# A change to a kernel

A Trainium2 kernel in Tile. Each change is traced through the code before it is run; then its result is given, and at the end why.

## The inputs

From the reference program:

~~~python
D_MODEL = 1024
BATCH = 1
SEQ = 512
DEPTH = 2
N_A_LAYERS = DEPTH // 2
N_B_LAYERS = DEPTH - N_A_LAYERS
Q_BLOCK = 128
NEG_INF = -1e30
NORM_EPS = 1e-6
NSA_HEADS = 16
NSA_GROUPS = 4
NSA_HPG = NSA_HEADS // NSA_GROUPS
NSA_DH = 64
CMP_BLOCK = 32
CMP_STRIDE = 16
CMP_HIDDEN = 256
SLC_BLOCK = 64
SLC_TOP = 16
WINDOW = 512
FORCE_SCORE = 1e4
NSA_IN_WIDTH = NSA_HEADS * NSA_DH + 6 * NSA_GROUPS * NSA_DH + 3 * NSA_HEADS
MLA_HEADS = 8
QK_NOPE = 128
QK_ROPE = 64
MLA_V = 128
Q_LORA = 384
KV_LORA = 256
ROPE_THETA = 10000.0
FFN_HIDDEN = -(-8 * D_MODEL // (3 * 256)) * 256
kernel_name = 'yoco_nsa_mla_hybrid'
_gather_bg = jax.vmap(jax.vmap(lambda src, idx: src[idx]))
~~~

## The kernel

This version passes the check below. Parts that the changes do not touch are left out, as marked.

~~~python
from contextlib import ExitStack
import numpy as np
import concourse.bass as bass
import concourse.tile as tile
from concourse import mybir
F32 = mybir.dt.float32
F32R = mybir.dt.float32r
AF = mybir.ActivationFunctionType
ALU = mybir.AluOpType
PSUM = bass.MemoryType.PSUM
P = 128
T = 512
NT = T // P
D = 1024
NC = D // P
# ... lines 16 to 18 left out
DH = 64
MH = 8
NOPE = 128
ROPE = 64
QL = 384
KVL = 256
# ... lines 25 to 27 left out
VECS = [("at", 8), ("f0", 8), ("f1", 8), ("kv", 8), ("ba", 8), ("kvc", 2), ("qa", 3), ("kn", 1), ("qn", 1),
# ... lines 29 to 37 left out
NSA_BANKS = {"S": ("x", 4), "acc": ("x", 4), "pt": ("pt", 3), "pv": ("pv", 1)}
# ... lines 39 to 47 left out
    def tile(self, shape, dtype, **kw):
        n = int(np.prod(shape[1:]))
        t = self.pool.tile([shape[0], -(-n // ALIGN) * ALIGN], dtype, **kw)[:, :n]
        if len(shape) == 2:
            return t
        names = "abcdef"[:len(shape) - 1]
        return t.rearrange(f"p ({' '.join(names)}) -> p {' '.join(names)}", **dict(zip(names, shape[1:])))
class Weights:
# ... lines 56 to 64 left out
    def raw(self, w, k0, nk, c0, n, gain=None, eng="dve"):
        ap = w[k0 * P:(k0 + nk) * P, c0:c0 + n].rearrange("(k p) n -> p k n", p=P)
        self.raws.append((ap, nk, n, None if gain is None else gain[:, k0:k0 + nk], eng))
        return len(self.raws) - 1
    def piece(self, key, r, k0, nk, c0, n):
        self.pieces.append((key, r, k0, nk, c0, n))
    def _dma(self):
        ap, nk, n, gain, eng = self.raws[self.n_dma]
        t = self.pool.tile([P, WRAW], F32, tag="wraw", name="wraw", bufs=RAW_BUFS)
        v = t[:, :nk * n].rearrange("p (k n) -> p k n", n=n)
# ... lines 75 to 78 left out
    def _rows(t, nk, n):
        m = -(-n // ALIGN) * ALIGN
        return t[:, :nk * m].rearrange("p (k n) -> p k n", n=m)[:, :, :n]
    def _high(self):
        nc = self.nc
        key, r, k0, nk, c0, n = self.pieces[self.n_high]
        gain = self.raws[r][3]
        while self.n_dma <= r:
            self._dma()
        src = self.raw_tiles[r][:, k0:k0 + nk, c0:c0 + n]
        h = self.pool.tile([P, WCONV], F32R, tag="wh", name="wh", bufs=HIGH_BUFS)
        hv = self._rows(h, nk, n)
        if gain is None:
            nc.scalar.copy(hv, src)
        else:
            for k in range(nk):
                nc.scalar.activation(hv[:, k], src[:, k], AF.Copy, scale=gain[:, k0 + k:k0 + k + 1])
        self.high[self.n_high] = (src, hv)
        self.n_high += 1
    def _low(self):
        nc = self.nc
        key, r, k0, nk, c0, n = self.pieces[self.n_low]
        gain, eng = self.raws[r][3], self.raws[r][4]
        src, hv = self.high.pop(self.n_low)
        l = self.pool.tile([P, WCONV], F32R, tag="wl", name="wl", bufs=LOW_BUFS)
        lv = self._rows(l, nk, n)
        if gain is None:
            e = nc.gpsimd if eng == "pool" else nc.vector
            e.tensor_tensor(lv, src, hv.bitcast(F32), op=ALU.subtract)
        else:
            for k in range(nk):
                nc.vector.scalar_tensor_tensor(lv[:, k], src[:, k], gain[:, k0 + k:k0 + k + 1], hv[:, k].bitcast(F32),
# ... lines 111 to 120 left out
    def look(self, high, low):
# ... lines 122 to 124 left out
        while self.n_low < min(self.n_take + low, self.n_high):
            self._low()
    def take(self, key, high=HIGH_AHEAD, low=LOW_AHEAD):
        i = self.n_take
        assert self.pieces[i][0] == key, (key, self.pieces[i])
        self.look(1 + min(high, 1), 1 + low)
        self.look(1 + high, 1 + low)
# ... lines 132 to 136 left out
def weave(main, fill):
    j = 0
    for i, f in enumerate(main):
        f()
        while j < len(fill) * (i + 1) // len(main):
# ... lines 142 to 145 left out
def in_order(entries):
    out, pos = [], 0
    for lag, f in entries:
        out.append((pos + lag, f))
        if lag == 0:
            pos += 1
    return [f for _, f in sorted(out, key=lambda e: e[0])]
def merge(a, b):
    pos = [(1.0 * (i + 0.5) / len(a), f) for i, f in enumerate(a)]
    pos += [(0.1 + 0.9 * (i + 0.5) / len(b), f) for i, f in enumerate(b)]
    return [f for _, f in sorted(pos, key=lambda e: e[0])]
class Kernel:
    def __init__(self, ctx, tc, a, out):
# ... lines 159 to 163 left out
        self.main = Aligned(ctx.enter_context(tc.tile_pool(name="main", bufs=1)))
        self.wp = Aligned(ctx.enter_context(tc.tile_pool(name="wp", bufs=1)))
        self.W = Weights(tc, self.wp)
# ... lines 167 to 179 left out
    def new_xhl(self, first):
        if first:
            x = self.main.tile([P, NC, T], F32R, tag="xT", name="xH")
            self.xH = [x[:, c] for c in range(NC)]
        else:
            x = [self.main.tile([P, 4, T], F32R, tag="xh" + n, name="xH") for n in "ab"]
            self.xH = [x[c // 4][:, c % 4] for c in range(NC)]
        x = self.main.tile([P, NC, T], F32R, tag="xl", name="xL")
# ... lines 188 to 207 left out
    def consts(self):
        nc, a = self.nc, self.a
        tmp = self.main.tile([P, T], F32, tag="ssq", name="idtmp")[:, :P]
# ... lines 211 to 231 left out
    def more_consts(self):
        nc, a, v = self.nc, self.a, self.v
        self.D0 = self.main.tile([P, T], F32, tag="dist", name="D0")
# ... lines 235 to 237 left out
        nc.scalar.dma_start(self.hs, a["c_hscale"])
        self.gk = []
        for nm in ("ks", "kw", "kc"):
            g = self.cst.tile([P, 1], F32, name="gq" + nm)
            nc.vector.tensor_scalar(g, v[nm], v["q"], -(DH ** -0.5), op0=ALU.mult, op1=ALU.mult)
            self.gk.append(g)
        self.g_qn = self.cst.tile([P, 1], F32, name="g_qn")
        nc.vector.tensor_scalar(self.g_qn, v["qn"], -((NOPE + ROPE) ** -0.5), None, op0=ALU.mult)
    UNITS = {"ksl": (1536, 256, "dve"), "vsl": (1792, 256, "dve"), "kc": (1024, 256, "pool"),
             "vc": (1280, 256, "pool"), "kw": (2048, 256, "dve"), "vwg": (2304, 304, "dve"),
             "q0": (0, 256, "dve"), "q1": (256, 256, "pool"), "q2": (512, 256, "pool"), "q3": (768, 256, "pool")}
    LEAD = ("ksl", "q0", "vwg")
    FILL = ("vsl", "kc", "q1", "w1k", "vc", "kw", "w1v", "q2", "q3")
    def plan(self):
        a, W = self.a, self.W
        w, wo = a["a_w_in"][0], a["a_w_out"][0]
        def kcols(key, w_, K, c0, n, eng="dve", ks=2, gain=None, step=4):
            for k0 in range(0, K, step):
                nk = min(step, K - k0)
                r = W.raw(w_, k0, nk, c0, n, gain, eng)
                for k in range(0, nk, ks):
                    W.piece(key, r, k, min(ks, nk - k), 0, n)
        for u in self.LEAD + self.FILL:
            if u in self.UNITS:
                c0, n, eng = self.UNITS[u]
                for _ in range(2 if u == "vwg" else 1):
                    kcols(u, w, NC, c0, n, eng, step=2 if u in ("ksl", "vwg") else 4)
            else:
                kcols(u, a[f"a_cmp_{u[2:]}_w1"][0], 16, 0, 256, "dve")
        for q in range(2):
            for dd in range(NC // 2):
                if q == 0 or dd > 1:
                    kcols(f"o{q}", wo[512 * q:512 * q + 512], 4, 256 * dd, 256, "pool" if q == 0 else "dve")
                elif dd == 0:
                    rr = [W.raw(wo[512:], 0, 4, 256 * e, 256, None, "dve") for e in range(2)]
                    for k in (0, 2):
                        for r in rr:
                            W.piece("o1", r, k, 2, 0, 256)
        def ffn(layer):
            wg, wd = a["ffn_w_gate_up"][layer], a["ffn_w_down"][layer]
            for jp in range(NFC // 2):
                for up in range(2):
                    kcols(f"gu{layer}", wg, NC, FF * up + 256 * jp, 256)
            for dp in range(D // 256):
# ... lines 282 to 295 stand in the diff
            for k in range(nk):
                W.piece(f"{key}{p}", r, k, 1, 0, n)
# ... lines 298 to 304 stand in the diff
        rr = [W.raw(wbo[512:], 0, 4, 256 * dd, 256, None, "dve") for dd in range(2)]
        for k in (0, 2):
            for r in rr:
                W.piece("bo1", r, k, 2, 0, 256)
        out(1, 2, 4, "dve")
        ffn(1)
    def begin_stage(self, first=False):
        self.new_xhl(first)
        self.ssq = self.main.tile([P, T], F32, name="ssq", tag="ssq")
    def finish_chunk(self, d, tmp, gain=None, tag=("qu", 2)):
        nc = self.nc
        x = self.xT(d)
        self.split(self.xH[d], self.xL[d], x, None if gain is None else gain[:, d:d + 1])
        if d == 0:
            nc.scalar.activation(self.ssq, x, AF.Square)
        else:
            sq = tmp.tile([P, T], F32, tag=tag[0], name="sq", bufs=tag[1])
            nc.scalar.activation(sq, x, AF.Square)
            nc.gpsimd.tensor_tensor(self.ssq, self.ssq, sq, op=ALU.add)
    def diagonals(self, out, ps, cols):
        nc = self.nc
        for c, cs in enumerate(cols):
            nc.vector.tensor_tensor_reduce(out=self.ssq[:, :P], in0=ps[:, cs], in1=self.ident, op0=ALU.mult, op1=ALU.add,
                                           scale=1.0, scalar=0.0, accum_out=out[:, c:c + 1])
    def row_ss(self, ps, tmp):
        nc = self.nc
        ms = tmp.tile([P, NT], F32, tag="ms", name="ms")
        self.mm(ps, self.ones, self.ssq, True, True)
        self.diagonals(ms, ps, [slice(t * P, (t + 1) * P) for t in range(NT)])
        nc.vector.tensor_scalar(ms, ms, 1.0 / D, EPS, op0=ALU.mult, op1=ALU.add)
        r = tmp.tile([P, NT], F32, tag="rcol", name="rcol")
        nc.gpsimd.tensor_tensor(r, ms, self.mhalf[:, :NT], op=ALU.pow)
        return ms, r
    def nsa(self):
        with ExitStack() as ctx:
            sb = self.pool(ctx, "nsa_sb")
            self.ps = self.pool(ctx, "nsa_ps", PSUM)
            self.kn = [sb.tile([P, NT, 256], F32, name=f"kn{br}") for br in range(2)]
            self.V = sb.tile([P, 2, NT, GROUPS, P], F32R, name="V")
            self.sg = sb.tile([P, NT, 48], F32, name="sg")
            self.E = sb.tile([P, NT], F32, name="E")
            self.KcH = sb.tile([P, P], F32R, name="KcH")
            self.KcL = sb.tile([DH, P], F32R, name="KcL")
            self.VC = sb.tile([P, GROUPS, P], F32R, name="VC")
# ... lines 349 to 355 left out
            self.pv = {}
# ... lines 357 to 361 left out
        tag, bufs = NSA_BANKS[kind]
        return self.ps.tile(list(shape), dtype, tag=tag, name=name, bufs=bufs)
    def o_parts(self, sb, g):
        if g not in self.parts:
            if g < SPLIT:
                x = self.main.tile([P, 2, 2, T], F32R, tag="xh" + "ab"[g], name="oHL")
# ... lines 368 to 389 left out
    def keys_feat(self, sb, br, g):
        nc = self.nc
        c = 32 * br
        tr = self.bank("pt", "trk")
        for t in range(NT):
            nc.tensor.transpose(tr[:DH, t * P:(t + 1) * P], self.kn[br][:, t, g * DH:(g + 1) * DH], self.ident)
        kh = sb.tile([P, T + 32], F32R, tag="kh", name="kh", bufs=3)[:, :T + c]
        kl = self.kls[self.n_kl % 3][:, :T + c]
        self.n_kl += 1
        gk = self.gk[br][:DH]
        for o in range(2):
            nc.scalar.activation(kh[64 * o:64 * o + 64, c:], tr[:DH], AF.Copy, scale=gk)
        nc.vector.scalar_tensor_tensor(kl[:DH, c:], tr[:DH], gk, kh[:DH, c:].bitcast(F32),
                                       op0=ALU.mult, op1=ALU.subtract)
        if br:
            nc.scalar.copy(kh[:, :c], self.KcH[:, 32 * g:32 * g + 32].bitcast(F32))
            nc.scalar.copy(kl[:DH, :c], self.KcL[:, 32 * g:32 * g + 32].bitcast(F32))
        self.kts[br, g] = (kh, kl)
    def score_pieces(self, sb, g, i, br):
# ... lines 409 to 412 left out
        st = {"tiles": []}
        def head(h):
# ... lines 415 to 425 left out
            S = []
            for lo, hi in zip(cuts, cuts[1:]):
                S.append(self.bank("S", "S"))
                self.mm(S[-1][:, :hi - lo], q, kh[:, lo:hi], True, False)
                self.mm(S[-1][:, :hi - lo], q, kl[:, lo:hi], False, True)
            sp = self.new_sp()
            m = 3e38
            parts = [(S[0][:, c0:c0 + w], 0, w)] if len(S) == 1 else [(S[0][:, c0:320], 0, 320 - c0),
                                                                    (S[1][:, :c0 + w - 320], 320 - c0, w)]
# ... lines 435 to 439 left out
            if br:
                nc.vector.tensor_tensor_reduce(out=st["c"][:, h], in0=S[0][:, :32], in1=self.Dc[:, i],
# ... lines 442 to 445 left out
            st["tiles"].append(sp)
# ... lines 447 to 454 left out
            sp = st["tiles"][h]
            nc.gpsimd.tensor_scalar(sp[:, :w], sp[:, :w], r, self.sg[:, i, c:c + 1], op0=ALU.mult, op1=ALU.mult)
            self.sps[g, i, br] = st["tiles"]
# ... lines 458 to 474 left out
    def value_pieces(self, sb, g, i, br):
# ... lines 476 to 496 left out
        def low(b):
            pt, ph, pl = st[b]
            nc.vector.tensor_tensor(pl, pt, ph.bitcast(F32), op=ALU.subtract)
        def product(b):
            if b == 0 and first:
                self.pv[g, i] = self.bank("pv", "pv")
            pv = self.pv[g, i]
# ... lines 504 to 507 left out
            if short:
                pv = pv[:DH]
                self.mm(pv, v[:, :DH], ph, start, False)
                self.mm(pv, v[:, DH:], ph, False, False)
                if cmp:
                    self.mm(pv, self.VC[:, g, :DH], st["c"], False, False)
                    self.mm(pv, self.VC[:, g, DH:], st["c"], False, False)
                self.mm(pv, v[:, :DH], pl, False, stop)
            else:
                self.mm(pv, v, ph, start, False)
                if cmp:
                    self.mm(pv, self.VC[:, g], st["c"], False, False)
                self.mm(pv, v, pl, False, stop)
        def halves():
            hi, lo = [self.pv[g, i][r * DH:(r + 1) * DH].rearrange("p (r o q) -> p r o q", o=2, q=P) for r in range(2)]
# ... lines 523 to 554 left out
        for b in range(n + 1):
# ... lines 556 to 559 left out
            if b < n:
                body.append(lambda b=b: low(b))
# ... lines 562 to 564 left out
    def attend(self, steps, score, value, fills):
        prev = None
        tail = []
        for n in range(len(steps) + 1):
            a = score(*steps[n]) if n < len(steps) else []
            body, end = value(*prev) if prev else ([], [])
            weave(merge(a, tail + body), fills[n])
            tail = end
            prev = steps[n] if n < len(steps) else None
        for f in tail + fills[len(steps) + 1]:
            f()
    def nsa_attention(self, sb):
        nc, a, W, bank = self.nc, self.a, self.W, self.bank
# ... lines 578 to 581 left out
        def late_ring():
            if "p" not in late:
                late["p"] = self.main.tile([P, NC, T], F32R, tag="xl", name="pring")
# ... lines 585 to 600 left out
        for c in range(NC):
            xc.append(self.new_sp())
            nc.sync.dma_start(xc[c], x[:, c])
            if c % 2 == 0:
                W.prefetch(c // 2 + 1, min(c // 2 + 1, 2))
            self.split(self.xH[c], self.xL[c], xc[c], self.v["at"][:, c:c + 1])
        self.more_consts()
        for kv in "kv":
            w2[kv] = sb.tile([P, 2, DH], F32, name="w2" + kv, tag="w2")
            nc.sync.dma_start(w2[kv], a[f"a_cmp_{kv}_w2"][0].rearrange("(k p) n -> p k n", p=P))
        blkHL = self.main.tile([P, 2, 2, 4, P], F32R, tag="xha", name="blkHL")
        cbuf = self.main.tile([P, 2048], F32, tag="xhb", name="cbuf")
# ... lines 613 to 645 left out
        def banks(u, b):
            if u == "q0":
                return [bank("S", "acc") for _ in range(2)]
            if u == "vwg" and b == 0:
                return [bank("acc", "acc"), bank("pv", "acc")]
            return [bank("acc", "acc") for _ in range(2)]
        def projection(u):
            st = {}
            def product(k, b, t):
                if k == 0 and b == 0 and t == 0:
                    st["banks"] = banks(u, b)
                if b == 0 and t == 0:
                    st["w"] = W.take(u)
# ... lines 659 to 668 left out
            def vwg_product(k, b, t):
                if k == 0 and t == 0:
                    st["banks"] = banks(u, b)
                if t == 0:
                    st["w"] = W.take(u)
# ... lines 674 to 696 left out
            def q_high(b, o):
                src, hi, _ = q_parts(b)[o]
                nc.scalar.copy(hi, src)
            def q_parts(b):
                g0 = 4 * int(u[1])
                qs = self.qs[:, g0:g0 + 4, 256 * b:256 * b + 256].rearrange("p (a o) q -> p a o q", o=2)
                tr = st["tr", b].rearrange("p a t q -> p a (t q)")
                return [(tr[DH * o:DH * o + DH], qs[:DH, :, o], qs[DH:, :, o]) for o in range(2)]
            def q_low(b):
                for src, hi, lo in q_parts(b):
# ... lines 707 to 717 left out
            if u in ("ksl", "kw"):
# ... lines 719 to 726 left out
                if br:
                    out.append((8, keys(1, 0)))
# ... lines 729 to 734 left out
            else:
# ... lines 736 to 738 left out
                if u == "q1":
                    out.append((9.5, keys(0, 1)))
            return out
        def compression(kv):
            st = {}
            def blocks(gg):
                if gg == 0:
                    st["b1"] = sb.tile([P, 256], F32, tag="b1", name="b1")
                    nc.scalar.dma_start(st["b1"], a["l_rows"][:, 256 * (kv == "v"):256 * (kv == "v") + 256])
# ... lines 748 to 753 left out
            def prepare(k):
                pos = self.v["pos_" + kv][:, 4 * k:4 * k + 4].unsqueeze(2).to_broadcast([P, 4, 31])
# ... lines 756 to 761 left out
            def product(k, j):
                if k == 0 and j == 0:
                    st["acc"] = bank("acc", "accm")
                wh, wl = W.take("w1" + kv)
                for kk in range(2):
                    m = 4 * k + 2 * j + kk
                    self.mm3(st["acc"][:, :256], blkHL[:, k % 2, 0, m % 4], blkHL[:, k % 2, 1, m % 4],
                             wh[:, kk], wl[:, kk], m == 0, m == 15)
            def gelu_a():
                zu = sb.tile([P, 2, 256], F32, tag="qu", name="zu", bufs=2)
                st["z"], st["u"] = z, u = zu[:, 0], zu[:, 1]
                nc.vector.tensor_tensor(z, st["acc"][:, :256], st["b1"], op=ALU.add)
# ... lines 774 to 784 left out
            def hidden():
                tr = bank("acc", "trh")
# ... lines 787 to 791 left out
            def k_out():
                st["o"] = o = bank("acc", "cmpo")
                for k in range(2):
                    self.mm(o[:, :DH], st["hT"][:, k], w2[kv][:, k], k == 0, k == 1)
# ... lines 796 to 803 left out
            def k_feat():
                tr = bank("acc", "trkc")
# ... lines 806 to 809 left out
            def v_out():
                o = bank("acc", "cmpo")
                for g in range(GROUPS):
                    for k in range(2):
                        self.mm(o[:32, g * DH:(g + 1) * DH], st["hT"][:, k, g * 32:(g + 1) * 32], w2[kv][:, k],
# ... lines 815 to 827 left out
            if kv == "k":
                return out + [(4.1, k_out), (5.1, k_factor), (6.1, k_scaled), (7.1, k_feat)]
            return out + [(4.1, v_out)]
        def work(units, extra=()):
            out = sum([compression(u[2:]) if u in ("w1k", "w1v") else projection(u) for u in units], [])
            return in_order(out + list(extra))
        keys = lambda br, g: (lambda: self.keys_feat(sb, br, g))
        def residual():
            late["on"] = True
            self.res = self.main.tile([P, NC, T], F32, tag="xT", name="xT")
# ... lines 838 to 842 left out
        for f in work(self.LEAD, [(-8, keys(0, 0))]):
# ... lines 844 to 846 left out
        fills = [[] for _ in range(len(steps) + 2)]
        fill = work(self.FILL)
        n0 = 0
        for n, at in enumerate(CUTS):
            k = len(fill) * at // CUTS[-1]
            fills[n] += fill[n0:k]
            n0 = k
        fills[RES_STEP].append(residual)
# ... lines 855 to 857 left out
        for (br, g), n in first.items():
            if n > 8:
                fills[n - 2].append(keys(br, g))
        o0, o1 = OUT_STEPS
        for j in range(NC * 4):
            fills[o0 + (o1 - o0) * j // (NC * 4)].append(lambda j=j: o_piece(0, j))
        fills[o0][:0] = [lambda: None] * 4
        self.attend(steps, lambda *s: self.score_pieces(sb, *s), lambda *s: self.value_pieces(sb, *s), fills)
# ... lines 866 to 870 left out
    def out_piece(self, key, d, k, nk, oh, ol, bank, pc):
        nc, W = self.nc, self.W
        if d % 2 == 0 and k % 2 == 0:
            pc[k, d // 2] = W.take(key)
        if k == 0:
            pc["acc", d] = bank("acc", "oacc")
        wh, wl = pc[k - k % 2, d // 2]
        cs = slice((d % 2) * P, (d % 2) * P + P)
        self.mm3(pc["acc", d], wh[:, k % 2, cs], wl[:, k % 2, cs], oh[k], ol[k], k == 0, k == nk - 1)
        if k == nk - 1:
            nc.vector.tensor_tensor(self.xT(d), pc.pop(("acc", d)), self.xT(d), op=ALU.add)
    def ffn(self, layer):
        nc, W = self.nc, self.W
        last = layer == 1
        with ExitStack() as ctx:
# ... lines 886 to 890 left out
            key = f"gu{layer}"
            acc = None
# ... lines 893 to 899 left out
            for jp in range(NFC // 2):
                acc = [[ps.tile([P, T], F32, tag="acc", name="acc", bufs=6) for _ in range(2)] for _ in range(2)]
                for up in range(2):
                    for pc in range(4):
                        wh, wl = W.take(key)
                        for j in range(2):
                            cs = slice(j * P, (j + 1) * P)
                            for k in range(2):
                                c = 2 * pc + k
                                self.mm3(acc[up][j], wh[:, k, cs], wl[:, k, cs], self.xH[c], self.xL[c],
# ... lines 910 to 912 left out
                for j in range(2):
# ... lines 914 to 916 left out
                    nc.vector.tensor_tensor(tg, acc[0][j], rB, op=ALU.mult)
                    nc.scalar.activation(tg, tg, AF.Silu)
                    nc.vector.tensor_tensor(tu, acc[1][j], rB, op=ALU.mult)
                    nc.vector.tensor_tensor(tu, tu, tg, op=ALU.mult)
                    self.split(hH[:, f], hL[:, f], tu)
            key = f"dn{layer}"
            if not last:
                self.begin_stage()
            for dp in range(NC // 2):
                acc = [ps.tile([P, T], F32, tag="acc", name="dacc", bufs=6) for _ in range(2)]
                for pc in range(NFC // 2):
                    wh, wl = W.take(key)
                    for j in range(2):
                        cs = slice(j * P, (j + 1) * P)
                        for k in range(2):
                            c = 2 * pc + k
                            self.mm3(acc[j], wh[:, k, cs], wl[:, k, cs], hH[:, c], hL[:, c], c == 0, c == NFC - 1)
                for j in range(2):
                    d = 2 * dp + j
                    if not last:
                        nc.vector.tensor_tensor(self.xT(d), acc[j], self.xT(d), op=ALU.add)
                        self.finish_chunk(d, sb)
                    else:
                        o = sb.tile([P, T], F32, tag="oo", name="oo", bufs=2)
                        nc.vector.tensor_tensor(o, acc[j], self.xT(d), op=ALU.add)
# ... lines 942 to 948 left out
    def mla_tables(self, sb):
        nc, a = self.nc, self.a
        self.M0 = self.main.tile([P, T], F32, tag="dist", name="M0")
        nc.scalar.dma_start(self.M0, a["c_mask"])
        cos = sb.tile([P, NT, ROPE], F32, tag="spB", name="cos", bufs=4)
        sin = sb.tile([P, NT, ROPE], F32, tag="spB", name="sin", bufs=4)
# ... lines 955 to 957 left out
        gpe = sb.tile([P, 2 * ROPE], F32, tag="spB", name="gpe", bufs=4)
        nc.scalar.dma_start(gpe, a["l_rows"][:, 512:])
        for j, nm in enumerate("kq"):
            gb = gpe[:, j * ROPE:(j + 1) * ROPE]
            gbb = gb.unsqueeze(1).to_broadcast([P, NT, ROPE])
            c = sb.tile([P, NT, ROPE], F32, name="tc" + nm)
            s = sb.tile([P, NT, ROPE], F32, name="ts" + nm)
# ... lines 965 to 967 left out
    def rope(self, sb, dst, src, nm, t, n):
        nc = self.nc
        tc_, ts_ = self.rope_t[nm]
        A = sb.tile([P, 2, ROPE], F32, tag="ra", name="ra", bufs=1)[:, :n]
        B = sb.tile([P, 2, ROPE], F32, tag="rb", name="rb", bufs=1)[:, :n]
        nc.vector.tensor_tensor(A, src, tc_[:, t].unsqueeze(1).to_broadcast([P, n, ROPE]), op=ALU.mult)
        nc.vector.tensor_tensor(B, src, ts_[:, t].unsqueeze(1).to_broadcast([P, n, ROPE]), op=ALU.mult)
        nc.gpsimd.tensor_tensor(dst[:, :, :32], A[:, :, :32], B[:, :, 32:], op=ALU.subtract)
        nc.gpsimd.tensor_tensor(dst[:, :, 32:], A[:, :, 32:], B[:, :, :32], op=ALU.add)
    def mla_attn(self, sb, ps):
        nc, W = self.nc, self.W
        BANKS = {"S": 2, "pt": 2, "pv": 1, "acc": 3}
# ... lines 980 to 983 left out
        kpe = sb.tile([P, NT, ROPE], F32, name="kpe")
        pess = sb.tile([P, NT], F32, name="pess")
        e = sb.tile([P, NT], F32, name="erow")
        low = {}
        def row_scales():
            ms, low["r"] = self.row_ss(bank("pt", "ssp"), sb)
            nc.vector.tensor_scalar(e, ms, EPS, None, op0=ALU.mult)
        def down(key, n, width, tags, parts, gain, lag):
            st = {"u": {}}
            def product(c, t):
                if c == 0:
                    st[t] = bank(tags[t], "acc")
                if t == 0:
                    st["w"] = W.take(key)
                wh, wl = st["w"]
                self.mm3(st[t][:, :width], self.xH[c][:, tok(t)], self.xL[c][:, tok(t)], wh[:, 0], wl[:, 0],
                         c == 0, c == NC - 1)
            def copied(t):
                if t == 0:
                    st["ss"] = sb.tile([P, NT], F32, tag="lss", name="lss", bufs=2)
                st["u"][t] = u = sb.tile([P, T], F32, tag="spA", name="lu", bufs=4)
                nc.scalar.copy(u[:, :width], st[t][:, :width])
            def squares(t):
                junk = sb.tile([P, T], F32R, tag="ph", name="lsq", bufs=2)
                nc.scalar.activation(junk[:, :n], st["u"][t][:, :n], AF.Square, accum_out=st["ss"][:, t:t + 1])
            def factors():
                nc.vector.scalar_tensor_tensor(st["ss"], st["ss"], 1.0 / n, e, op0=ALU.mult, op1=ALU.add)
                nc.gpsimd.tensor_tensor(st["ss"], st["ss"], self.mhalf[:, :NT], op=ALU.pow)
            def scaled(t):
                u = st["u"][t]
                nc.vector.tensor_scalar(u[:, :n], u[:, :n], st["ss"][:, t:t + 1], None, op0=ALU.mult)
            def feat(c):
                st["tr"] = tr = bank("pt", "trl")
                for t in range(NT):
                    nc.tensor.transpose(tr[:, tok(t)], st["u"][t][:, c * P:(c + 1) * P], self.ident)
                nc.scalar.activation(parts()[0][:, c], tr, AF.Copy, scale=gain[:, c:c + 1])
            def feat_low(c):
                h, l = parts()
                nc.vector.scalar_tensor_tensor(l[:, c], st["tr"], gain[:, c:c + 1], h[:, c].bitcast(F32),
                                               op0=ALU.mult, op1=ALU.subtract)
            def rope_key(t):
                pe = sb.tile([P, ROPE], F32, tag="pe", name="pe", bufs=2)
                nc.vector.tensor_scalar(pe, st["u"][t][:, KVL:KVL + ROPE], low["r"][:, t:t + 1], None, op0=ALU.mult)
                sq = sb.tile([P, ROPE], F32, tag="pesq", name="pesq", bufs=2)
                nc.scalar.activation(sq, pe, AF.Square, accum_out=pess[:, t:t + 1])
                self.rope(sb, kpe[:, t].unsqueeze(1), pe.unsqueeze(1), "k", t, 1)
            def key_squares():
                nc.vector.tensor_scalar(pess, pess, 1.0 / (NOPE + ROPE), EPS, op0=ALU.mult, op1=ALU.add)
            out = []
            for c in range(NC):
                for t in range(NT):
# ... lines 1035 to 1055 stand in the diff
        pc = {}
        def tokens(part):
            if "tok" not in low:
                low["tok"] = self.main.tile([P, NC * T], F32, tag="xl", name="tok_buf")
            tb = low["tok"]
            if part == "kn":
                return tb[:, 0:1024].rearrange("p (t h d) -> p t h d", t=NT, h=2)
            if part == "qn":
                return tb[:, 1024:2048].rearrange("p (t h d) -> p t h d", t=NT, h=2)
            if part == "kp":
                return tb[:, 2048:3072].rearrange("p (t h r d) -> p t h r d", t=NT, h=2, r=2)
            return tb[:, 3072:3584].rearrange("p (t h d) -> p t h d", t=NT, h=2)
        def keys(p):
            st = {"w": []}
            def product(t, k):
                if t == 0:
                    st["w"].append(W.take(f"kb{p}"))
                    if k == 0:
                        V[p] = [sb.tile([P, 2, NT, P], F32R, tag="V" + x, name="V" + x, bufs=2) for x in "HL"]
# ... lines 1075 to 1080 stand in the diff
            def squares(t):
                st["ss", t] = ss = sb.tile([P, 2], F32, tag="mss", name="mss", bufs=4)
                for h in range(2):
                    nc.scalar.activation(tokens("kn")[:, t, h], view(t)[:, h, 0], AF.Square, accum_out=ss[:, h:h + 1])
                nc.scalar.copy(V[p][0][:, :, t], view(t)[:, :, 1])
            def factors(t):
                ss = st["ss", t]
                nc.vector.tensor_scalar(ss, ss, 1.0 / (NOPE + ROPE), pess[:, t:t + 1], op0=ALU.mult, op1=ALU.add)
                nc.gpsimd.tensor_tensor(ss, ss, self.mhalf[:, :2], op=ALU.pow)
                nc.vector.tensor_tensor(V[p][1][:, :, t], view(t)[:, :, 1], V[p][0][:, :, t].bitcast(F32), op=ALU.subtract)
            def scaled(t):
                ss = st["ss", t]
                nc.vector.tensor_tensor(tokens("kn")[:, t], view(t)[:, :, 0],
                                        ss.unsqueeze(2).to_broadcast([P, 2, NOPE]), op=ALU.mult)
                for h in range(2):
                    nc.gpsimd.tensor_scalar(tokens("kp")[:, t, h], kpe[:, t].unsqueeze(1).to_broadcast([P, 2, ROPE]),
                                            ss[:, h:h + 1], 1.0, op0=ALU.mult, op1=ALU.mult)
            out = []
            for t in range(NT):
                out += [(0, lambda t=t, k=k: product(t, k)) for k in range(2)]
                out += [(-0.9, lambda t=t: squares(t)), (0.2, lambda t=t: factors(t)), (0.5, lambda t=t: scaled(t))]
# ... lines 1102 to 1108 stand in the diff
                if k == 0:
                    st[t] = bank("acc", "qacc")
                wh, wl = st["w"][k]
                self.mm3(st[t][:, :384], qaH[:, k, tok(t)], qaL[:, k, tok(t)], wh[:, 0], wl[:, 0], k == 0, k == 2)
                if t == NT - 1:
                    W.look(min(k, 1), 1 if k else 0)
            def view(t):
                return st[t][:, :384].rearrange("p (h d) -> p h d", h=2)
            def squares(t):
                st["ss", t] = ss = sb.tile([P, 2], F32, tag="mss", name="mssq", bufs=4)
                junk = tokens("qn")[:, t].rearrange("p h d -> p (h d)")[:, :NOPE + ROPE]
                for h in range(2):
                    nc.scalar.activation(junk, view(t)[:, h], AF.Square, accum_out=ss[:, h:h + 1])
            def factors(t):
                self.rsqrt(st["ss", t], st["ss", t], NOPE + ROPE)
            def scaled(t):
                ss = st["ss", t]
                st["u", t] = u = sb.tile([P, 2, ROPE], F32, tag="qpu", name="qpu", bufs=2)
                nc.vector.tensor_tensor(tokens("qn")[:, t], view(t)[:, :, :NOPE],
                                        ss.unsqueeze(2).to_broadcast([P, 2, NOPE]), op=ALU.mult)
                nc.vector.tensor_tensor(u, view(t)[:, :, NOPE:], ss.unsqueeze(2).to_broadcast([P, 2, ROPE]), op=ALU.mult)
            def rotated(t):
                self.rope(sb, tokens("qp")[:, t], st["u", t], "q", t, 2)
            out = []
            for t in range(NT):
                out += [(0, lambda t=t, k=k: product(t, k)) for k in range(3)]
                out += [(-0.9, lambda t=t: squares(t)), (0.2, lambda t=t: factors(t)), (3.3, lambda t=t: scaled(t)),
                        (4.3, lambda t=t: rotated(t))]
            return out
        def feature_major(part, h):
            p, d = h // 2, hd[h]
            st = {}
            def turned():
                st["tr"] = tr = bank("pt", "tr" + part)
                for t in range(NT):
                    src = tokens(part)[:, t]
                    src = src.rearrange("p h d -> p (h d)") if part == "qp" else src[:, h % 2]
                    nc.tensor.transpose(tr[:, tok(t)], src.rearrange("p r d -> p (r d)") if part == "kp" else src, self.ident)
                sc = -((NOPE + ROPE) ** -0.5)
                if part == "qp":
                    for o in range(2):
                        hd[2 * p + o]["qp"] = q = sb.tile([P, T], F32R, tag="qp", name="qp", bufs=3)
                        s = slice(64 * o, 64 * o + 64)
                        nc.scalar.activation(q[s], tr[s], AF.Copy, scale=sc)
                    return
                for x in "HL":
# ... lines 1155 to 1159 left out
            def low_part():
                tr = st["tr"]
                sc = -((NOPE + ROPE) ** -0.5)
# ... lines 1163 to 1173 left out
        def keys_feat(h):
            return feature_major("kn", h) + feature_major("kp", h)
        def queries_feat(p):
            return feature_major("qn", 2 * p) + feature_major("qn", 2 * p + 1) + feature_major("qp", 2 * p)
        sps = {}
        def score_pieces(h):
            st = {}
            def block(n):
                d, i = hd[h], QORDER[n]
                w = P * (i + 1)
                nk = max(256, w)
                S = bank("S", "S")
                So = S[:, :nk]
                self.mm(So, d["qnH"][:, tok(i)], d["knH"][:, :nk], True, False)
                self.mm(So, d["qnH"][:, tok(i)], d["knL"][:, :nk], False, False)
                self.mm(So, d["qnL"][:, tok(i)], d["knH"][:, :nk], False, False)
                self.mm(So, d["qp"][:, tok(i)], d["kpH"][:, :nk], False, False)
                self.mm(So, d["qp"][:, tok(i)], d["kpL"][:, :nk], False, True)
# ... lines 1192 to 1194 left out
                nc.vector.tensor_tensor_reduce(out=sp[:, :w], in0=S[:, :w], in1=self.M0[:, T - w:], op0=ALU.add,
# ... lines 1196 to 1208 left out
        for x in edge:
            nc.vector.tensor_scalar(x[:, :P], self.ident, 0.0, None, op0=ALU.mult)
        def value_pieces(h):
            st = {}
            def transposed(b):
                pt = bank("pt", "pt")
                for i in range(b, NT):
                    nc.tensor.transpose(pt[:, tok(i)], sps[h, i][:, tok(b)], self.ident)
                c = b * P
                if b == NT - 1:
                    st[b] = pt[:, c:], edge[0][:, P:], edge[1][:, P:], edge
                else:
                    ph, pl = [sb.tile([P, T], F32R, tag="p" + x, name="p" + x, bufs=2) for x in "hl"]
                    st[b] = pt[:, c:], ph[:, c:], pl[:, c:], (ph[:, c:], pl[:, c:])
                nc.scalar.copy(st[b][1], st[b][0])
            def low_part(b):
                src, ph, pl, _ = st[b]
                nc.vector.tensor_tensor(pl, src, ph.bitcast(F32), op=ALU.subtract)
            def product(b):
                if b == 0:
                    st["pv"] = bank("pv", "pv")
                ph, pl = st[b][3]
                VH, VL = [v[:, h % 2, b] for v in V[h // 2]]
                o = st["pv"][:, min(b * P, T - 256):]
                self.mm(o, VH, ph, b == 0, False)
                self.mm(o, VL, ph, False, False)
                self.mm(o, VH, pl, False, b == NT - 1)
            def high_out():
                if h % 2 == 0:
                    oT[h // 2] = [sb.tile([P, 2, T], F32R, tag="mo" + x, name="mo" + x, bufs=3) for x in "hl"]
                nc.scalar.copy(oT[h // 2][0][:, h % 2], st["pv"])
            def low_out():
                oh, ol = oT[h // 2]
                nc.vector.tensor_tensor(ol[:, h % 2], st["pv"], oh[:, h % 2].bitcast(F32), op=ALU.subtract)
            body = [lambda: transposed(0)]
            for b in range(NT):
                if b + 1 < NT:
                    body.append(lambda b=b: (low_part(b), transposed(b + 1)))
                else:
                    body.append(lambda b=b: low_part(b))
                body.append(lambda b=b: product(b))
            return body, [high_out, low_out]
        def o_piece(q, j):
            oh, ol = [[oT[2 * q + k // 2][x][:, k % 2] for k in range(4)] for x in range(2)]
# ... lines 1253 to 1266 stand in the diff
        fills[4] = in_order(queries(3))
        fills[5] = in_order(keys(3) + queries_feat(3) + keys_feat(6) + keys_feat(7) + o_pieces(0, 8))
        fills[6] = in_order(o_pieces(8, 18))
        fills[7] = in_order(o_pieces(18, 30))
        fills[8] = in_order(o_pieces(30, 32))
        self.attend([(h,) for h in range(MH)], score_pieces, value_pieces, fills)
        self.begin_stage()
        for j in MLA_OUT_ORDER:
            o_piece(1, j)
            if j % 4 == 3:
                self.finish_chunk(j // 4, sb, self.v["f1"], tag=("spA", 4))
def yoco_kernel(tc, a, out):
    with ExitStack() as ctx:
        Kernel(ctx, tc, a, out).run()
def shape_constants():
    f = np.float32
    p = np.arange(P)[:, None]
    u = np.arange(T)[None, :] - (T - P)
    dist = np.where(u <= p, (p - u).astype(f), f(BIG)).astype(f)
    mask = np.where(u <= p, f(0), f(BIG)).astype(f)
    j = np.arange(32)[None, None, :]
    t = (np.arange(NT)[None, :, None] * P + p[:, :, None])
    ok = (16 * j + 31 <= t) & (j < 31)
    cdist = np.where(ok, (t - 16 * j).astype(f) - f(15.5), f(BIG)).astype(f)
    inv = (f(10000.0) ** (-np.arange(0, ROPE, 2, dtype=f) / f(ROPE))).astype(f)
    ang = (np.arange(T, dtype=f)[:, None] * inv[None, :]).astype(f)
    def rows(v):
        return np.concatenate([v, v], axis=1).reshape(NT, P, ROPE).swapaxes(0, 1)
    return {"c_dist": dist, "c_mask": mask, "c_cdist": cdist,
            "c_hscale": np.broadcast_to(np.tile((2.0 ** (-(np.arange(HEADS) + 1.0))).astype(f).reshape(GROUPS, 1, 4),
                                                (1, 2, 1)).reshape(1, GROUPS, 8), (P, GROUPS, 8)),
            "c_cos": rows(np.cos(ang).astype(f)), "c_sin": rows(np.sin(ang).astype(f))}
def layouts(a):
    def cols(v):
        return np.asarray(v).reshape(-1, P).T
    def dup(v):
        return np.concatenate([np.asarray(v)] * 2).reshape(P, 1)
    src = {
        "at": cols(a["a_attn_norm"][0]), "f0": cols(a["ffn_norm"][0]), "f1": cols(a["ffn_norm"][1]),
        "kv": cols(a["kv_norm"]), "ba": cols(a["b_attn_norm"][0]), "kvc": cols(a["kv_c_norm"]),
        "qa": cols(a["b_q_a_norm"][0]), "kn": cols(a["kv_k_norm"][:NOPE]), "qn": cols(a["b_q_norm"][0][:NOPE]),
        "q": dup(a["a_q_norm"][0]), "ks": dup(a["a_kslc_norm"][0]), "kw": dup(a["a_kwin_norm"][0]),
        "kc": dup(a["a_kcmp_norm"][0]), "rowok": (np.arange(P)[:, None] >= 31).astype(np.float32),
        "pos_k": cols(a["a_cmp_pos_k"][0]), "pos_v": cols(a["a_cmp_pos_v"][0]),
# ... lines 1311 to 1336 left out
~~~

## The check

Each version is built for the chip and then run in the instruction-level simulator with its race detector on. The run must end, and the outputs must be finite and agree with the reference within bounds. A version can fail by a data race, a semaphore race, a deadlock, NaN or inf, wrong values, a read of memory that it has not written, or a refusal by the build. The simulator fills memory that was never written with NaN and refuses most reads of bytes that still belong to an earlier tile. Tile gives a tile its slot at its first write; tiles of one tag take their slots in the order in which the code first writes them, while other ready work may be reordered; a deadlock over slots is found when the kernel is built.

## Change 1, to the kernel above

~~~diff
--- before.py
+++ after.py
@@ -282,14 +282,11 @@
                 kcols(f"dn{layer}", wd, NFC, 256 * dp, 256)
         ffn(0)
         wka, wqa = a["kv_w_a"], a["b_w_q_a"][0]
-        for k0, nk in ((0, 3), (3, 3), (6, 2)):
-            r = W.raw(wka, k0, nk, 0, KVL + ROPE, self.v["kv"], "dve")
-            for k in range(nk):
-                W.piece("kva", r, k, 1, 0, KVL + ROPE)
-        for k0, nk in ((0, 3), (3, 3), (6, 2)):
-            r = W.raw(wqa, k0, nk, 0, QL, self.v["ba"], "dve")
-            for k in range(nk):
-                W.piece("qa", r, k, 1, 0, QL)
+        for key, w_, n, gain in (("qa", wqa, QL, self.v["ba"]), ("kva", wka, KVL + ROPE, self.v["kv"])):
+            for k0, nk in ((0, 3), (3, 3), (6, 2)):
+                r = W.raw(w_, k0, nk, 0, n, gain, "dve")
+                for k in range(nk):
+                    W.piece(key, r, k, 1, 0, n)
         wkb, wqb, wbo = a["kv_w_b"], a["b_w_q_b"][0], a["b_w_out"][0]
         def up(key, w_, nk, n, p, eng):
             r = W.raw(w_, 0, nk, n * p, n, None, eng)
@@ -298,7 +295,7 @@
         def out(q, d0, d1, eng):
             for dd in range(d0, d1):
                 kcols(f"bo{q}", wbo[512 * q:512 * q + 512], 4, 256 * dd, 256, eng)
-        for key, p in (("kb", 0), ("qb", 0), ("kb", 1), ("qb", 1), ("qb", 2), ("kb", 2), ("qb", 3)):
+        for key, p in (("qb", 0), ("kb", 0), ("qb", 1), ("kb", 1), ("qb", 2), ("kb", 2), ("qb", 3)):
             up(key, *((wkb, 2, 512) if key == "kb" else (wqb, 3, 384)), p, "dve")
         up("kb", wkb, 2, 512, 3, "pool")
         out(0, 0, 4, "dve")
@@ -1035,21 +1032,20 @@
                     out.append((0, lambda c=c, t=t: product(c, t)))
                     if c == NC - 1:
                         out.append((-0.9, lambda t=t: copied(t)))
-                if c == 0 and key == "kva":
+                if c == 0 and key == "qa":
                     out.append((6, row_scales))
             out += [(t / 4 - 0.3, lambda t=t: squares(t)) for t in range(NT)] + [(1, factors)]
             out += [(lag + t / 10, lambda t=t: scaled(t)) for t in range(NT)]
             for c in range(n // P):
                 out += [(lag + 1 + 1 * c, lambda c=c: feat(c)), (lag + 2 + 1 * c, lambda c=c: feat_low(c))]
             if width > n:
-                out += [(4 + 3 * t, lambda t=t: rope_key(t)) for t in range(NT)] + [(18, key_squares)]
+                out += [(1 + 2 * t, lambda t=t: rope_key(t)) for t in range(NT)] + [(9, key_squares)]
             return out
-        ckH = sb.tile([P, 2, T], F32R, name="ckH")
-        ckL = sb.tile([P, 2, T], F32R, name="ckL")
-        def q_parts():
-            if "qa" not in low:
-                low["qa"] = [self.main.tile([P, 3, T], F32R, tag="xh" + x, name="qa") for x in "ab"]
-            return low["qa"]
+        qa = [sb.tile([P, 3, T], F32R, name="qa" + x) for x in "HL"]
+        def ck_parts():
+            if "ck" not in low:
+                low["ck"] = [self.main.tile([P, 2, T], F32R, tag="xh" + x, name="ck") for x in "ab"]
+            return low["ck"]
         hd = {h: {} for h in range(MH)}
         V = {}
         oT = {}
@@ -1075,6 +1071,7 @@
                 if k == 0:
                     st[t] = bank("acc", "kacc")
                 wh, wl = st["w"][k]
+                ckH, ckL = ck_parts()
                 self.mm3(st[t], ckH[:, k, tok(t)], ckL[:, k, tok(t)], wh[:, 0], wl[:, 0], k == 0, k == 1)
             def view(t):
                 return st[t].rearrange("p (h s d) -> p h s d", h=2, s=2)
@@ -1102,7 +1099,7 @@
             return out
         def queries(p):
             st = {"w": []}
-            qaH, qaL = q_parts()
+            qaH, qaL = qa
             def product(t, k):
                 if t == 0:
                     st["w"].append(W.take(f"qb{p}", *((1, 0) if k == 2 else ())))
@@ -1253,14 +1250,13 @@
             self.out_piece(f"bo{q}", j // 4, j % 4, 4, oh, ol, lambda _, name: bank("S" if q and j // 4 in MLA_S_CHUNKS else "acc", name), pc)
         def o_pieces(a, b):
             return [(0, lambda j=j: o_piece(0, j)) for j in range(a, b)]
-        lead = down("kva", KVL, KVL + ROPE, ("acc", "acc", "acc", "pv"), lambda: (ckH, ckL), self.v["kvc"], 8)
-        lead += down("qa", QL, QL, ("S", "S", "acc", "acc"), q_parts, self.v["qa"], 4)
+        lead = down("qa", QL, QL, ("acc", "acc", "acc", "pv"), lambda: qa, self.v["qa"], 8)
+        lead += down("kva", KVL, KVL + ROPE, ("S", "S", "acc", "acc"), ck_parts, self.v["kvc"], 4)
+        lead += queries(0) + keys(0) + queries_feat(0) + queries(1) + keys_feat(0) + keys_feat(1) + keys(1)
         for f in in_order(lead):
             f()
-        for f in in_order(keys(0) + queries(0) + keys_feat(0) + keys_feat(1) + queries_feat(0) + keys(1)):
-            f()
         fills = [[] for _ in range(MH + 2)]
-        fills[0] = in_order(keys_feat(2) + queries(1))
+        fills[0] = in_order(keys_feat(2))
         both = in_order(queries_feat(1) + queries(2) + keys_feat(3))
         fills[1], fills[2] = both[:len(both) // 2 + 8], both[len(both) // 2 + 8:]
         fills[3] = in_order(keys(2) + queries_feat(2) + keys_feat(4) + keys_feat(5))
~~~

### Trace

1. The hunks, in order.
 - Plan, down weights: the raws and pieces of `qa` now come before those of `kva`; the 3, 3, 2 grouping stays.
 - Plan, up weights: the order becomes qb0, kb0, qb1, kb1, qb2, kb2, qb3, then kb3.
 - `down`: `row_scales` hangs on `qa`; `rope_key` lags become 1+2t, `key_squares` 9.
 - Buffers: `qa` becomes two own `sb` tiles of [P,3,T]; `ck` becomes lazy `main` tiles of tags `xha` and `xhb`.
 - `keys.product` fetches `ck_parts()`; `queries` binds `qa`.
 - Schedule: qa goes first on banks acc, acc, acc, pv with lag 8. kva follows on S, S, acc, acc with lag 4. One `in_order` also holds queries(0), keys(0), queries_feat(0), queries(1), keys_feat(0), keys_feat(1) and keys(1). `fills[0]` keeps only keys_feat(2).

2. Does each `W.take` meet its key? Takes follow the lag-0 products: qa ×8, kva ×8, then qb0 ×3 (`if t == 0`, k = 0..2), kb0 ×2, qb1 ×3 and kb1 ×2. Next come qb2 in `both`, kb2 in fills[3], qb3 in fills[4] and kb3 in fills[5]. In fills[5] the lag-0 products of keys(3) precede `o_pieces`, so `bo0` follows kb3. The plan has this same order, so the assert holds.

3. Can the weight slots jam? The new neighbour is kva followed by queries. kva's last piece is read by the products at positions 60 to 63, all traced before the qb0 take at 64. From there queries holds its three pieces with the same `(1, 0)` limit at k = 2 and the same `W.look` calls. The transitions from queries to keys and back existed in the old order qb0, kb1, qb1. The buffer counts are on left-out lines; what is held at once inside queries or keys does not rise.

4. Positions of qa. Products run at 0 to 31. `row_scales` is appended after the four c=0 products: 4+6 = 10. `copied(t)` is at 28.1 to 31.1, squares at 31.7 to 32.45, `factors` at 33 and scaled at 40 to 40.3. feat and feat_low span 41 to 44. `e` is written at 10, before `factors` reads it at 33. At equal keys the sort is stable and the list has feat_low(c) before feat(c+1), so `st["tr"]` is not replaced too early. `qaL[:, 2]` is written at 44, well before queries reads it at 64.

5. Positions of kva. Products run at 32 to 63. Its S banks and two acc banks are taken from 32 on, after qa's banks were copied out by 31.1. Its `lu` tiles are written at 60.1 to 63.1; the four `spA` slots are last read for qa at 43. Squares end at 64.45, `factors` is at 65, scaled at 68 to 68.3. feat(0) is at 69, feat_low(0) and feat(1) at 70, feat_low(1) at 71. rope_key is at 65, 67, 69, 71 and key_squares at 73.

6. Is `xha`/`xhb` overwritten while `xH` is still needed? `low["ck"] = [self.main.tile(...)]` runs in feat(0) at 69, and the first write is that feat's activation. The last reads of `xH` are kva products at 63. Tile gives the slot after release, which depends on all accessors; nothing earlier waits on `ck`. The stored 4 KiB is below the 8 KiB that `[P, 4, T]` already gives the tag. At the far end `self.begin_stage()` takes the tags again after `attend`, and the last `ck` reader is keys(3) in fills[5]. This closes without a cycle.

7. The same question for `xl`. `tok_buf` is first written by queries(0) squares(0): three products at 64 to 66, so 67−0.9 = 66.1. The last `xL` read is at 63, so the order is right although the lists are merged.

8. Do keys(0) read finished data? queries(0) has 12 products at 64 to 75, keys(0) eight at 76 to 83. `ckL[:, 1]` is written at 71, before 76. keys factors(0) sits at 78.2 and reads `pess`, finished by key_squares at 73. scaled(0) at 78.5 reads `kpe`, finished at 71. The shorter rope lags are therefore still long enough, with a margin of several positions.

9. Three acc banks. queries(0) scaled(t) fall at 70.3, 73.3, 76.3 and 79.3. The t=3 bank is wanted at 73, with t=0 free since 70.3. keys(0) wants banks at 76, 78, 80 and 82; frees precede them at 73.3, 76.3, 79.3 and 78.5. No wait is circular.

10. Four `mss` slots are shared. keys squares at 77.1, 79.1, 81.1 and 83.1 need the queries tiles, last read at 70.3, 73.3, 76.3 and 79.3. `qpu` has two slots, with each rotated one position after its scaled. `ra` and `rb` are used inside one `rope` call; the call at 71 precedes rotated(0) at 71.3.

11. Are token buffers rewritten before they are turned? queries_feat(0) starts at 84 at lag 0, after rotated(3) at 80.3. It then meets queries(1) as queries_feat(1) meets queries(2) in `both`. keys_feat(0) comes after queries(1), so keys(0) scaled(3) at 84.5 has passed. The new adjacency is keys_feat(1) before keys(1). With the kp turn at q, the kn turn is at q−1 and keys(1) squares(0) rewrites kn at q+2.1; kp follows at q+3.5. The `feature_major` lag list is left out, so q rests on lag-0 turns; there is room of more than two positions. queries(1)'s `qn` stays until queries_feat(1) reads it, since keys(1) writes only kn and kp.

12. Operands. `qa` and `ck` stay F32R SBUF tiles written by ScalarE activation and VectorE `scalar_tensor_tensor`, then read by TensorE. The Trainium skill's PSUM page bars GpSimd and DMA from PSUM; neither reads it here. Each bank tag gets its own tile and each group is copied out before reuse.

13. Space. The `sb` pool gains 12 KiB and loses 8 KiB, a net 4 KiB per partition. The total cannot be formed, since weight sizes and several tile lines are left out. The remaining doubt is small.

14. Forecast. The riskiest new access is `ck` over `xH`; feat(0) at 69 after the last product at 63 closes it, and `tok_buf` at 66.1 closes likewise. Takes match the plan and the slots free in traced order. The unseen SBUF total and the unseen lags are the only residue. The version should pass.

Verdict before the run: it passes the check (chance of passing: 82 in 100).

### Result

The version passed the check. It also gave the right result on a Trainium2 chip.

## Why change 1 passed

A near version deadlocked:

~~~text
DeadlockException: Deadlock detected!
Tile wh_8064 (needed by I-8065, InstTensorCopy from kernel.py::92) is waiting for a slot of tag 'wh' (without tag= or offset=, a tile's tag is its name) of pool 'wp' (bufs=4); all of that tag's slots are held by wh_7863, wh_7973, wh_7985, wh_7992.
Tile wraw_8620 (needed by I-8621, InstDMACopy from kernel.py::75) is waiting for a slot of tag 'wraw' (without tag= or offset=, a tile's tag is its name) of pool 'wp' (bufs=3); all of that tag's slots are held by wraw_7977, wraw_8070, wraw_8336.
[cut]
~~~

From that version to this one:

~~~diff
--- before.py
+++ after.py
@@ -1253,10 +1253,9 @@
         lead = down("qa", QL, QL, ("acc", "acc", "acc", "pv"), lambda: qa, self.v["qa"], 8)
         lead += down("kva", KVL, KVL + ROPE, ("S", "S", "acc", "acc"), ck_parts, self.v["kvc"], 4)
-        q1 = queries(1)
-        lead += queries(0) + keys(0) + queries_feat(0) + q1[:14] + keys_feat(0) + keys_feat(1) + keys(1)
+        lead += queries(0) + keys(0) + queries_feat(0) + queries(1) + keys_feat(0) + keys_feat(1) + keys(1)
         for f in in_order(lead):
             f()
         fills = [[] for _ in range(MH + 2)]
-        fills[0] = in_order(q1[14:] + keys_feat(2))
+        fills[0] = in_order(keys_feat(2))
         both = in_order(queries_feat(1) + queries(2) + keys_feat(3))
         fills[1], fills[2] = both[:len(both) // 2 + 8], both[len(both) // 2 + 8:]
~~~

The easiest place to break is the weight-slot chain between `queries(1)` and `keys(1)`. `queries.product` takes three `qb1` pieces at `t == 0` and reads them until its last `t`, so none of the three `wh` slots is freed before the tenth of the 12 products, the last reader of the first piece. With `W.take(f"qb{p}", *((1, 0) if k == 2 else ()))`, the first `kb1` piece is the fourth; `keys(1)` then wants the second, a fifth.

This version puts all of `queries(1)` in `lead` before `keys(1)`. Every reader of the three pieces is thus traced before `kb1` is taken, and their slots free.

The near version put `q1[:14]` (t = 0 and 1, seven entries each) before `keys(1)` and `q1[14:]` in `fills[0]`. Its last six products then follow `keys(1)`. Their `acc` banks come after those of `keys(1)`, whose products need the fifth `wh`, which needs the fourth of those six products, the last reader of the first `qb1` piece. The message shows `wh` with bufs=4 and all four held, wh_8064 waiting; the four are likely three `qb1` and one `kb1` piece. The waiting `wraw` likely follows from it. The deciding rule, first write in code order per tag, comes from the stated slot rule; the four slots come from the message. The near version has no program, so nothing of it reached a chip.

The trace in hindsight. The forecast was right. Step 3 came nearest: it saw that queries holds three pieces and that the transition to keys existed before, but it did not name the need for the readers of the `qb1` pieces to precede the take that wants a fifth `wh`.

Step 4 is false in "`qaL[:, 2]` is written at 44, well before queries reads it at 64": products k = 0, 1, 2 of t = 0 sit at 64, 65, 66, so that slice is first read at 66. The conclusion stands.

Steps 3, 11 and 13 rested on left-out lines: buffer counts, the `feature_major` lags and the SBUF total. The pass settles that the build finds room and no slot cycle, and the chip run gave the right result.

To carry over. When a schedule that shares weight slots is merged or cut, check that every reader of the pieces held is traced before the next block takes more pieces than the free slots allow, and check the bank tag that orders those readers.
